# A change to a kernel

A Trainium2 kernel in Tile. Each change is traced through the code before it is run; then its result is given, and at the end why.

## The inputs

From the reference program:

~~~python
D_MODEL = 1024
BATCH = 1
SEQ = 256
DEPTH = 2
HEAD_DIM = 64
POOL_WIDTH = D_MODEL // 4
POOL_WINDOWS = (2, 4, 8, 16)
N_POOL_GROUPS = len(POOL_WINDOWS)
POOL_GROUP_DIM = POOL_WIDTH // N_POOL_GROUPS
CONV_WIDTH = (3 * D_MODEL) // 8
CONV_KERNEL = 31
SGU_WIDTH = D_MODEL - POOL_WIDTH - CONV_WIDTH
SGU_HEADS = SGU_WIDTH // HEAD_DIM
CHUNK = 128
D_MIX = POOL_WIDTH + CONV_WIDTH + SGU_WIDTH
D_IN = POOL_WIDTH + 2 * CONV_WIDTH + 2 * SGU_WIDTH
D_FF = ((8 * D_MODEL // 3 + 127) // 128) * 128
N_EXPERTS = 8
TOP_K = 2
D_FF_EXPERT = 7 * D_MODEL // 2
N_MOD = 6
EPS = 1e-6
CTX_LEN = 256
GRID_W = 64
HG_WIDTH = D_MODEL // 2
HG_DIM = 128
HG_HEADS = HG_WIDTH // HG_DIM
CHUNK_2 = 64
DA_WIDTH = D_MODEL // 4
DA_HEADS = 4
DA_V = DA_WIDTH // DA_HEADS
DA_QK = DA_V // 2
DA_QK_WIDTH = DA_HEADS * 2 * DA_QK
Q_BLOCK = 128
ROPE_THETA = 10000.0
ROPE_AXIS_DIM = DA_QK // 2
FT_WIDTH = D_MODEL // 4
FT_GROUPS = 4
MIX_WIDTH = HG_WIDTH + DA_WIDTH + FT_WIDTH
def setup_inputs(seed=0):
    out = dict(first_inputs(seed))
    for name, value in second_inputs(seed + 1).items():
        if name != "x":
            out[name + "_2"] = value
    return out
def setup_inputs(seed=0):
    import zlib
    import numpy as np
    out = dict(_drawn_inputs(seed))
    spreads = {}
    factors = {'conv_b': 5.903,
     'conv_ln_b': 4.011,
     'router_b': 4.011,
     'norm_g_2': 3.037,
     'hg_lb_logits_2': 8.0,
     'hg_onorm_2': 8.0,
     'da_subln_2': 8.0}
    for name, (base, spread) in spreads.items():
        noise = np.random.default_rng([zlib.crc32(name.encode()), seed]).standard_normal(out[name].shape)
        drawn = base * np.exp(spread * noise) if base else spread * noise
        out[name] = __import__('jax').numpy.asarray(drawn.astype(out[name].dtype))
    for name, factor in factors.items():
        out[name] = (out[name] * factor).astype(out[name].dtype)
    return out
~~~

## The kernel

This version passes the check below. Parts that the changes do not touch are left out, as marked.

~~~python
import math
from contextlib import ExitStack
import numpy as np
import concourse.bass as bass
import concourse.tile as tile
from concourse import mybir
F32 = mybir.dt.float32
F32R = mybir.dt.float32r
I32 = mybir.dt.int32
U8 = mybir.dt.uint8
AF = mybir.ActivationFunctionType
ALU = mybir.AluOpType
# ... lines 13 to 63 left out
class Task:
    def __init__(self, b, gen, res, key):
        self.b, self.gen, self.res, self.key, self.at = b, gen, res, key, None
    def step(self, n=1):
        for _ in range(n):
# ... lines 69 to 74 left out
class Builder:
    def __init__(self, tc, A, out, es, taps=None):
# ... lines 77 to 84 left out
        w = [pool(f"w{i}", n) for i, n in enumerate(W_BUFS)]
        h = [pool(f"h{i}", n) for i, n in enumerate(H_BUFS)]
        sp = [pool(f"s{i}", n) for i, n in enumerate(S_BUFS)]
        k = [pool(f"k{i}", n) for i, n in enumerate(K_BUFS)]
        g = [pool(f"g{i}", n) for i, n in enumerate(G_BUFS)]
        m = [pool(f"m{i}", n) for i, n in enumerate(M_BUFS)]
        a = [pool(f"a{i}", n, space=bass.MemoryType.PSUM) for i, n in enumerate(A_BUFS)]
        pt = [pool(f"t{i}", n, space=bass.MemoryType.PSUM) for i, n in enumerate(T_BUFS)]
        a0, a1, t0, t1, t2 = [a[0]], [a[1]], [pt[0]], [pt[1]], [pt[2]]
        s0, s1, s2, s3 = sp
        wl, hl = [w[0], w[1]] * 3 + [w[0], w[2]], [h[0], h[1]] * 2 + [h[0], h[2], h[0]]
        w1, h1, hm = [w[1]] * 3 + [w[2]], [h[1]] * 2 + [h[2]], [h[0], h[0], w[2]] + [h[0], h[0], h[2]]
# ... lines 97 to 126 left out
    def s2(self, *shape, dt=F32, pool=None):
        return self.shaped(self.tile(pool or self.R.s, 512, dt), shape)
# ... lines 129 to 138 left out
    def m1(self, w, dt=F32):
        return self.tile(self.R.m, 16, dt)[:, :w]
# ... lines 141 to 157 left out
    def tapx(self, name, xs):
        for t in range(2):
            for n in range(2):
                self.tap(f"{name}_{t}_{n}", xs[t][n])
# ... lines 162 to 170 left out
    def wparts(self, dram):
        kt, n = dram.shape[1], dram.shape[2]
        st = max(1, 1024 // n)
        for k0 in range(0, kt, st):
            ks = min(st, kt - k0)
            src = self.wload(dram[:, k0:k0 + ks])
            h, l = (self.shaped(self.htile(), (ks, n)) for _ in range(2))
            self.split(h, l, src)
            yield k0, ks, h, l
    def mm3(self, ps, lh, ll, rh, rl, first, last, start=None):
        mm = self.nc.tensor.matmul
        before = self.mark
        skip = start is not None
        i = mm(ps, lh, rh, start=start if skip else first, stop=False, skip_group_check=skip)
        if first:
# ... lines 186 to 209 left out
    def burst(self, products):
        first, *rest = products
        i = self.nc.tensor.matmul(*first[0], **first[1])
# ... lines 213 to 218 left out
    def half_rsqrt(self, h, w):
        V = self.nc.vector
        j = self.m1(w, I32)
        V.tensor_scalar(j, h.bitcast(I32), -0.5, float(0x5F3759DF - 0x400000 - 2 ** 31), op0=ALU.mult, op1=ALU.add)
        y = j.bitcast(F32)
        for _ in range(3):
            t, z = self.m1(w), self.m1(w)
# ... lines 226 to 230 left out
    def rsqrt(self, x, w, n):
        h = self.m1(w)
# ... lines 233 to 237 left out
    def rstd(self, ss):
        V, m = self.nc.vector, self.m1(8)
        h, y = m[:, 0:1], m[:, 1:2]
        V.scalar_tensor_tensor(h, ss[:, 0:1], 0.5 * EPS, ss[:, 1:2], op0=ALU.add, op1=ALU.add)
        V.tensor_scalar(y.bitcast(I32), h.bitcast(I32), -0.5, float(0x5F3759DF - 0x400000 - 2 ** 31),
# ... lines 243 to 249 left out
    def rstd_rows(self, xs):
        r = []
        for t in range(2):
            ss = self.m1(2)
# ... lines 254 to 260 left out
    def xnorm(self, xs, r, pool=None):
# ... lines 262 to 288 left out
    def norm_affine(self, xs, Aff, Bff):
        return [self.affine_split(ps, kp, Aff, Bff) for kp, ps in enumerate(self.scaled_t(xs, self.rstd_rows(xs)))]
# ... lines 291 to 377 left out
    def proj(self, *a):
        for _ in self.proj_parts(*a):
            pass
    def proj_parts(self, H, w, n, evac, kind="a"):
        ps = [self.acc(n, kind=kind) for _ in range(2)]
# ... lines 383 to 398 left out
    def ffn(self, H, gu, dn, nu, part, size=2, fine=False):
# ... lines 400 to 402 left out
        def unit(u):
            ps = [self.acc(2, 256, kind="aw") for _ in range(2)]
# ... lines 405 to 421 left out
        def down(si, n):
            sec = secs[si]
            ka, kb = 2 * sec[0], 2 * sec[-1] + 2
            ps = [self.acc(512, kind="aw") for _ in range(2)]
# ... lines 426 to 441 left out
        for kind, i in todo:
            yield from unit(i) if kind == "u" else down(*i)
            yield
    def wout(self, M, w, korder, done, both=False):
        for k in korder:
            if not isinstance(M[k], tuple):
# ... lines 448 to 451 left out
                for q, j in enumerate(ks):
# ... lines 453 to 466 left out
    def add_gated(self, xs, t, n, ps, G):
        V = self.nc.vector
        y = self.st(512)
        V.tensor_mul(y, ps, G)
        V.tensor_add(xs[t][n], y, xs[t][n])
    def mixer1(self, l, H, M):
# ... lines 473 to 484 left out
        for i in range(4):
            ps = [self.acc(256) for _ in range(2)]
# ... lines 487 to 516 left out
        def v_evac(t, ps):
            st, mv = self.m1(6), self.m1(2)
# ... lines 519 to 560 left out
        pt = [self.tp(384) for _ in range(2)]
        yn = []
        for t in range(2):
            for i in range(3):
                nc.tensor.transpose(pt[t][:, i * 128:i * 128 + 128], ys[i][:, t * 128:t * 128 + 128], idn)
            st, mv = self.m1(6), self.m1(2)
# ... lines 567 to 633 left out
    def block1_mix(self, xs, m, l):
# ... lines 635 to 638 left out
        yield from self.mixer1(l, H, M)
    def block1_out(self, xs, m, l):
        M = self.M1
        def done(n, ps):
            G = self.gate_bc(m, 2, 0, n)
            for t in range(2):
                self.add_gated(xs, t, n, ps[t], G)
        yield from self.wout(M, self.A["wout"][l], KO, done)
    def block1_ffn(self, xs, m):
# ... lines 648 to 650 left out
        G = [self.gate_bc(m, 5, 0, n) for n in range(2)]
        def part(si, nsec, t, n, ps):
            self.add_gated(xs, t, n, ps, G[n])
        yield from self.ffn(H, self.A["fgu"], self.A["fdn"], 11, part)
    def moe(self, xs, m):
# ... lines 656 to 658 left out
        keep = [self.affine_f32(ps, kp, Aff, Bff, self.xpools[0])
                for kp, ps in enumerate(self.scaled_t(xs, self.rstd_rows(xs)))]
        rw = self.pp("rw").rearrange("p (k e) -> p k e", k=8)
        rb = self.m1(8)
        nc.gpsimd.dma_start(rb, A["router_b"][0:1].to_broadcast([P, 8]))
        lg = self.m1(16).rearrange("p (t e) -> p t e", t=2)
# ... lines 665 to 669 left out
        self.hrow = [self.dram(T) for _ in range(2)]
# ... lines 671 to 682 left out
        def m28():
            return self.m1(16).rearrange("p (t e) -> p t e", t=2)
# ... lines 685 to 687 left out
        def top(v):
            mx = self.m1(2)
            V.tensor_reduce(mx, v, AX.X, ALU.max)
            c = m28()
            V.tensor_tensor(c, v, bc8(mx), op=ALU.is_ge)
            V.tensor_tensor(c, c, rev, op=ALU.mult)
            r = self.m1(2)
            V.tensor_reduce(r, c, AX.X, ALU.max)
            oh = m28()
            V.tensor_tensor(oh, rev, bc8(r), op=ALU.is_equal)
            return mx, oh
        m1_, oh1 = top(lg)
        l2 = m28()
        V.scalar_tensor_tensor(l2, oh1, -3.0e38, lg, op0=ALU.mult, op1=ALU.add)
        m2_, oh2 = top(l2)
        d = self.m1(2)
        V.tensor_sub(d, m2_, m1_)
        e2 = self.m1(2)
        S.activation(e2, d, AF.Exp)
        w1, w2 = self.m1(2), self.m1(2)
        V.tensor_scalar(w1, e2, 1.0, None, op0=ALU.add)
        V.reciprocal(w1, w1)
        V.tensor_mul(w2, e2, w1)
        cp = self.cp
        cw = cp.tile([P, 2, 8], F32, name="cw")
        sel = cp.tile([P, 2, 8], F32, name="sel")
        pos = cp.tile([P, 2, 8], F32, name="pos")
        t1 = m28()
        V.tensor_tensor(t1, oh1, bc8(w1), op=ALU.mult)
        V.tensor_tensor(cw, oh2, bc8(w2), op=ALU.mult)
        V.tensor_add(cw, cw, t1)
        V.tensor_add(sel, oh1, oh2)
        tri = self.cc("tri")
        pc = self.ms(8)
        for t in range(2):
            nc.tensor.matmul(pc, ones, sel[:, t], start=t == 0, stop=t == 1)
        n8 = self.m1(8)
        V.scalar_tensor_tensor(n8, pc, 8.0, self.cc("rev8"), op0=ALU.mult, op1=ALU.subtract)
        cnt8 = self.m1(8)
        V.tensor_copy(cnt8, pc)
        for t in range(2):
            ps = self.ms(8)
            if t:
                nc.tensor.matmul(ps, ones, sel[:, 0], start=True, stop=False)
            nc.tensor.matmul(ps, tri, sel[:, t], start=t == 0, stop=True)
            V.scalar_tensor_tensor(pos[:, t], ps, 1.0, sel[:, t], op0=ALU.add, op1=ALU.mult)
        V.tensor_scalar(pos, pos, 1.0, None, op0=ALU.subtract)
        b8 = [P, 8, 8]
        less = self.g1(64).rearrange("p (a b) -> p a b", a=8)
        V.tensor_tensor(less, n8[:, None, :].to_broadcast(b8), n8[:, :, None].to_broadcast(b8), op=ALU.is_lt)
        rank = self.m1(8)
        V.tensor_reduce(rank, less, AX.X, ALU.add)
        i8 = self.cc("iota")[:, 0:8]
        perm = self.g1(64).rearrange("p (a b) -> p a b", a=8)
        V.tensor_tensor(perm, rank[:, None, :].to_broadcast(b8), i8[:, :, None].to_broadcast(b8), op=ALU.is_equal)
        def ranked(out, v):
            j = self.g1(64).rearrange("p (a b) -> p a b", a=8)
            V.tensor_tensor(j, perm, v[:, None, :].to_broadcast(b8), op=ALU.mult)
            V.tensor_reduce(out, j, AX.X, ALU.add)
        eid = cp.tile([P, 8], I32, name="eid")
        f8 = self.m1(8)
        ranked(f8, i8)
        V.tensor_copy(eid, f8)
        caps = self.m1(8)
        V.memset(caps[:, 0:4], 64.0)
        V.memset(caps[:, 4:8], 128.0)
        c8 = self.m1(8)
        ranked(c8, cnt8)
        V.tensor_sub(c8, c8, caps)
        mx = self.m1(1)
        V.tensor_reduce(mx, c8, AX.X, ALU.max)
        V.tensor_scalar(mx, mx, 128.0, None, op0=ALU.add)
        cnt = cp.tile([P, 1], I32, name="cnt")
        V.tensor_copy(cnt, mx)
        pos_r = cp.tile([P, 2, 8], F32, name="pos_r")
        cwt = cp.tile([P, 2, 8, 2], F32, name="cwt")
        for t in range(2):
            ranked(pos_r[:, t], pos[:, t])
            ranked(cwt[:, t, :, 0], cw[:, t])
            V.tensor_copy(cwt[:, t, :, 1], self.cc("tok1")[:, t:t + 1].to_broadcast([P, 8]))
        self.tap("cw", cw)
        self.tap("pos", pos)
        G = [self.gate_bc(m, 5, 0, n) for n in range(2)]
        G2 = self.s2(512)
        for n in range(2):
# ... lines 773 to 778 stand in the diff
        nmax = nc.values_load(cnt[0:1, 0:1], min_val=0, max_val=512)
        with self.tc.If(nmax > 128):
            r, self.R = self.R, self.R0
# ... lines 782 to 788 stand in the diff
    def slots(self, pos, cwt, r, width, Dt=None):
        nc, V = self.nc, self.nc.vector
        Dt = self.s2(2, 128) if Dt is None else Dt
        i0 = self.cc("iota")[:, 0:width]
        for t in range(2):
            o = Dt[:, t]
            if width == 64:
                o = o.rearrange("p (a b) -> p a b", a=2)
                i0 = self.cc("iota")[:, None, 0:64].to_broadcast([P, 2, 64])
            V.tensor_scalar(o, i0, pos[:, t, r:r + 1], None, op0=ALU.is_equal)
        pw = self.tp(2)
        for t in range(2):
            nc.tensor.matmul(pw, Dt[:, t].bitcast(F32), cwt[:, t, r], start=t == 0, stop=t == 1)
        w = self.m1(3)
        V.tensor_copy(w[:, 0:1], pw[:, 0:1])
        V.tensor_scalar(w[:, 1:2], pw[:, 1:2], 1.0, None, op0=ALU.subtract)
        V.tensor_scalar(w[:, 2:3], pw[:, 1:2], 129.0, None, op0=ALU.subtract)
        idx = self.m1(1, I32)
        V.tensor_scalar(idx, pw[:, 1:2], 1.0, 0.0, op0=ALU.subtract, op1=ALU.max)
        return w, idx
    def rows_at(self, DT, w):
        for t in range(2):
            self.nc.vector.tensor_scalar(DT[:, t], self.cc("iota"), w[:, 1 + t:2 + t], None, op0=ALU.is_equal)
    def fetch(self, out, n, idx):
        self.nc.gpsimd.indirect_dma_start(
            out=out, out_offset=None, in_=self.hrow[n][:, :],
            in_offset=bass.IndirectOffsetOnAxis(ap=idx[:out.shape[0]], axis=0))
    def overflow(self, eids, pos, cwt, G, xs):
        nc = self.nc
        V, S, idn = nc.vector, nc.scalar, self.cc("ident")
        for r in range(8):
            gu, dn = self.expert("mgu", eids[r]), self.expert("mdn", eids[r])
            mt = self.shaped(self.htile(), (8, 128))
            DT, act = mt[:, 2:4], mt[:, 4:8]
            w, idx = self.slots(pos, cwt, r, 128, mt[:, 0:2])
            self.rows_at(DT, w)
            Xg = self.wtile()
            Xh, Xl = (self.shaped(self.tile(self.R.turn("w"), 1024, F32R), (8, 128)) for _ in range(2))
            for n in range(2):
                self.fetch(Xg[:, n * 512:n * 512 + 512], n, idx)
                ps = self.tp(4, 128)
                for q in range(4):
                    nc.tensor.transpose(ps[:, q], Xg[:, n * 512 + q * 128:n * 512 + q * 128 + 128], idn)
                self.split(Xh[:, 4 * n:4 * n + 4], Xl[:, 4 * n:4 * n + 4], ps)
            pn = [self.acc(512) for _ in range(2)]
            for u in range(14):
                ps = self.tp(512)
                for pc in range(2):
                    for k0, ks, h, l in self.wparts(gu(u, slice(None), slice(pc * 4, pc * 4 + 4))):
                        for q in range(ks):
                            k = pc * 4 + k0 + q
                            self.mm3(ps, Xh[:, k], Xl[:, k], h[:, q], l[:, q], k == 0, k == 7)
                a = self.glu_evac(ps)
                pt = self.tp(2, 128)
                for q in range(2):
                    nc.tensor.transpose(pt[:, q], a[:, q * 128:q * 128 + 128], idn)
                self.split(act[:, 0:2], act[:, 2:4], pt)
                for q, _, h, l in self.wparts(dn(slice(None), slice(2 * u, 2 * u + 2))):
                    k = 2 * u + q
                    for n in range(2):
                        sl = slice(n * 512, n * 512 + 512)
                        self.mm3(pn[n], act[:, q], act[:, 2 + q], h[:, 0, sl], l[:, 0, sl], k == 0, k == 27)
            for n in range(2):
                yy = self.shaped(self.htile(), (2, 512))
                y = self.tile(self.R.turn("w"), 1024)[:, :512]
                self.scatter(pn[n], w[:, 0:1], G[n], y, yy[:, 0], yy[:, 1], DT, xs, n)
    def scatter(self, pn, ws, G, y, yh, yl, DT, xs, n):
        nc = self.nc
        nc.vector.scalar_tensor_tensor(y, pn, ws, G, op0=ALU.mult, op1=ALU.mult)
        self.split(yh, yl, y)
        for t in range(2):
            ps = self.ms(512)
# ... lines 861 to 873 stand in the diff
            if r == 4:
                yield "alone"
            X, DT, ws = nxt
            steps = self.expert64(eids[r], X) if r < 4 else self.expert128(eids[r], X)
            for at in steps:
                if at == "next":
                    if r < 7:
                        nxt = ready(r + 1)
                elif at is None:
                    yield
                else:
                    pn = at
            if r < 4:
                y = self.s2(512)
                self.nc.vector.scalar_tensor_tensor(y, pn, ws, G2, op0=ALU.mult, op1=ALU.mult)
                for t in range(2):
                    for n in range(2):
                        ps, sl = self.ms(512), slice(64 * n, 64 * n + 64)
                        self.nc.tensor.matmul(ps, DT[sl, t], y[sl], start=True, stop=True)
                        self.nc.vector.tensor_add(xs[t][n], ps, xs[t][n])
            else:
                for n in range(2):
# ... lines 896 to 906 stand in the diff
        self.nc.scalar.copy(X, ps)
        return X
    def inputs128(self, idx):
        X = []
        for n in range(2):
            g = self.s2(512)
            self.fetch(g, n, idx)
            ps = self.transpose4(g, 4)
            hh, hl = (self.s2(4, 128, dt=F32R, pool=self.xpools[0]) for _ in range(2))
            self.split(hh, hl, ps)
            X += [(hh[:, q], hl[:, q]) for q in range(4)]
        return X
    def expert64(self, reg, X):
        nc = self.nc
        gu, dn = self.expert("mgu", reg), self.expert("mdn", reg)
        act, pn = {}, []
        def units(p):
            ps = self.acc(512)
            for c in range(2):
                todo = []
                for k0 in (4 * c, 4 * c + 2):
                    w = [self.wload(gu(2 * p + g, slice(None), slice(k0, k0 + 2))) for g in range(2)]
                    todo += [((ps[64 * g:64 * g + 64], X[:, k0 + j], w[g][:, j]),
                              dict(start=k0 + j == 0, stop=k0 + j == 7)) for j in range(2) for g in range(2)]
                self.burst(todo)
                if c == 0:
                    yield
            act[p] = self.glu_evac(ps)
        def turn(p):
            a, pt = act[p], self.tp(2, 128)
            with self.tc.issue_after(self.last.ins):
                for q in range(2):
                    nc.tensor.transpose(pt[:, q], a[:, q * 128:q * 128 + 128], self.cc("ident"))
            act[p] = self.g1().rearrange("p (a b) -> p a b", a=2)
            nc.scalar.copy(act[p], pt)
        def down(p):
            if not pn:
                pn.append(self.acc(512, kind="aw"))
            todo = []
            for i in range(4):
                g, q = divmod(i, 2)
                k = 4 * p + i
                w = self.wload(dn(slice(None), slice(k, k + 1)))
                todo += [((pn[0][64 * n:64 * n + 64], act[p][:, q, 64 * g:64 * g + 64], w[:, 0, n * 512:n * 512 + 512]),
                          dict(start=k == 0, stop=k == 27)) for n in range(2)]
            self.burst(todo)
        for p in range(7):
            yield from units(p)
            yield
            if p:
                down(p - 1)
                turn(p)
                yield
            else:
                turn(0)
            if p == 3:
                yield "next"
        down(6)
        yield pn[0]
    def expert128(self, reg, X):
        nc = self.nc
        idn = self.cc("ident")
        gu, dn = self.expert("mgu", reg), self.expert("mdn", reg)
        act, pn = {}, []
        def unit(u):
            ps = self.acc(512)
            for pc in range(2):
                for k0, ks, h, l in self.wparts(gu(u, slice(None), slice(pc * 4, pc * 4 + 4))):
                    for q in range(ks):
                        k = pc * 4 + k0 + q
                        self.mm3(ps, *X[k], h[:, q], l[:, q], k == 0, k == 7)
            a = self.glu_evac(ps)
            if u % 2 == 0:
                act[u // 2] = (self.sa(4, 128, dt=F32R), self.sa(4, 128, dt=F32R))
            ah, al = act[u // 2]
            pt = self.tp(2, 128)
            for q in range(2):
                nc.tensor.transpose(pt[:, q], a[:, q * 128:q * 128 + 128], idn)
            o = 2 * (u % 2)
            self.split(ah[:, o:o + 2], al[:, o:o + 2], pt)
        def down(p):
            if not pn:
                pn.extend(self.acc(512, kind="aw") for _ in range(2))
            ah, al = act[p]
            for k1 in (0, 2):
                for q, _, h, l in self.wparts(dn(slice(None), slice(4 * p + k1, 4 * p + k1 + 2))):
# ... lines 993 to 1015 left out
        xs = []
# ... lines 1017 to 1030 left out
    def build(self):
# ... lines 1032 to 1034 left out
        xs = self.load_x(A["x"])
# ... lines 1036 to 1048 left out
        G2, G3 = [task(self.gemv_layer(m2[l], A, "mod", l, grow(l)), self.R1, k)
                  for l, k in ((0, "fill"), (1, "lead"))]
        self.plan(xs, m, m2, sh, task, G0, G1, G2, G3)
# ... lines 1052 to 1054 left out
    def plan(self, xs, m, m2, sh, task, G0, G1, G2, G3):
# ... lines 1056 to 1062 left out
        G2.step(4)
# ... lines 1064 to 1068 left out
        for _ in range(8):
            B.step()
            G2.step()
        weave(B, (G2, 1), (G1, 1), label="ffn")
        G1.run()
        G2.run()
# ... lines 1075 to 1128 left out
    def ctx_stream(self, m2, sh):
        xc = self.load_x(self.A["ctx"])
        yield from self.stream2(xc, m2[0], 0, 1, sh[0], "ctx")
    def ctx_keys(self, m2, sh):
# ... lines 1133 to 1135 left out
        yield from self.mixer2(1, H, sh[1], None, "keys")
    def lat_stream(self, xs, m, l, sh):
        yield from self.stream2(xs, m, l, 0, sh, "lat")
# ... lines 1139 to 1147 left out
    def stream2(self, xs, m, l, i, shared, kind):
        A = self.A
# ... lines 1150 to 1153 left out
        yield from self.mixer2(l, H, shared, M, kind)
        yield "mixed"
        res = [xs]
        ss = self.m1(4).rearrange("p (t n) -> p t n", t=2)
        yg = [[None, None], [None, None]]
        def gated(t, n, y, G):
            self.sumsq(y, ss[:, t, n:n + 1])
            yg[t][n] = self.st(512)
            self.nc.vector.tensor_mul(yg[t][n], y, G)
        def done(n, ps):
            G = self.gate_bc(m, 2, i, n)
            for t in range(2):
                gated(t, n, ps[t], G)
# ... lines 1167 to 1170 left out
        yield from self.wout(M, A["wout2"][l], KO2, done, kind == "lat")
        xs = res[0]
# ... lines 1173 to 1175 left out
        ss = self.m1(4).rearrange("p (t n) -> p t n", t=2)
        ys = [[None, None], [None, None]]
        G = {}
        def part(si, nsec, t, n, ps):
# ... lines 1180 to 1184 left out
            if si == nsec - 1:
                if t == 0:
                    G[n] = self.gate_bc(m, 5, i, n)
                gated(t, n, ys[t][n], G[n])
        yield "normed"
        yield from self.ffn(H, A["f2gu"][l], A["f2dn"][l], 11, part, fine=kind == "ctx")
# ... lines 1191 to 1216 left out
    def mixer2(self, l, H, sh, M, kind):
# ... lines 1218 to 1276 left out
        on = []
# ... lines 1278 to 1320 left out
        def keys():
            KT.extend(self.sb(512) for _ in range(2))
# ... lines 1323 to 1335 left out
            sh.KT = [self.dram(P, 256) for _ in range(2)]
            sh.dv = [self.dram(P, 256) for _ in range(2)]
# ... lines 1338 to 1363 left out
        if lat:
# ... lines 1365 to 1372 left out
            def dense():
                for c, ev in ((3, ev_v), (4, ev_g)):
                    yield from self.proj_parts(H, w2[c], 512, ev)
# ... lines 1376 to 1391 left out
            for _ in attn:
                pass
            assert out
            for _ in dense:
                pass
            yield from out
            return
        else:
# ... lines 1400 to 1406 left out
            yield from attn
# ... lines 1408 to 1423 left out
        yield from self.rec_out(qT, v, gn, sh, M, lat, r)
# ... lines 1425 to 1449 left out
    def rec_levels(self, lf, qT, kT, lat):
# ... lines 1451 to 1453 left out
        for t in range(2):
# ... lines 1455 to 1467 left out
            if lat:
                pe = self.acc(4, 128, kind="e")
                pat = self.pat(t, 8 if t == 0 else 4)
                for h in range(4):
                    for i, x in enumerate(ls[t]):
# ... lines 1473 to 1475 left out
            for g in range(2):
# ... lines 1477 to 1479 left out
                for d in range(2):
                    E.append([])
                    for l0 in (0, 2):
                        e = self.wtile().rearrange("p (l h t) -> p l h t", l=2, h=4)
                        rhs = self.pat(d, i0 + l0, 2)
                        for h0 in (0, 2):
                            pe = self.acc(2, 2, 128, kind="e")
                            for h in range(2):
                                for i, x in enumerate(ls[d]):
# ... lines 1489 to 1493 left out
                for li, hb in enumerate(names):
# ... lines 1495 to 1522 left out
    def rec_out(self, qT, v, gn, sh, M, lat, parts):
# ... lines 1524 to 1542 left out
        ss = self.m1(8)
        for t in range(2):
            ps = self.acc(4, 128, kind="sc")
            for h in range(4):
                terms = [(Sd[t], v[t].rearrange("p (a b) -> p a b", a=4)),
                         (Sx[t], v[1 - t].rearrange("p (a b) -> p a b", a=4))] + inter[t]
                for i, (x, y) in enumerate(terms):
# ... lines 1550 to 1552 left out
            V.tensor_reduce(ss[:, t * 4:t * 4 + 4], sq, AX.X, ALU.add)
# ... lines 1554 to 1604 left out
    def diff_attn(self, l, qd, KT, vals, M, nk, lam_init, lat):
# ... lines 1606 to 1614 left out
        dots = self.m1(2)
        V.tensor_reduce(dots, pr.rearrange("p (a b) -> p a b", a=2), AX.X, ALU.add)
        S.activation(dots, dots, AF.Exp)
        lam = self.m1(1)
# ... lines 1619 to 1623 left out
        for qt in range(2):
            y = self.g1()
            for h in range(4):
                ps_, sums = [], self.m1(2)
                pq = [self.acc(nk, kind="sc") for _ in range(2)]
# ... lines 1629 to 1636 left out
                for mm_ in range(2):
                    ps = pq[mm_]
                    mx = self.m1(1)
                    V.tensor_reduce(mx, ps, AX.X, ALU.max, negate=True)
# ... lines 1641 to 1643 left out
                r = self.m1(2)
# ... lines 1645 to 1658 left out
            ss = self.m1(4)
            V.tensor_reduce(ss, sq.rearrange("p (a b) -> p a b", a=4), AX.X, ALU.add)
# ... lines 1661 to 1683 left out
def _constants():
# ... lines 1685 to 1703 left out
    for j, h in enumerate(LEVELS):
# ... lines 1705 to 1723 left out
    for g, w in enumerate((2, 4, 8, 16)):
# ... lines 1725 to 1811 left out
def _program(nc, shapes, taps=()):
    A = {}
    for name, (shape, dt) in shapes.items():
        A[name] = nc.dram_tensor(f"in_{name}_dram", shape, mybir.dt.from_np(dt), kind="ExternalInput").ap()
# ... lines 1816 to 1822 left out
def kernel(**inputs):
    import concourse.bacc as bacc
    from concourse.bass_utils import run_bass_kernel_spmd as run
# ... lines 1826 to 1830 left out
~~~

## The check

Each version is built for the chip and then run in the instruction-level simulator with its race detector on. The run must end, and the outputs must be finite and agree with the reference within bounds. A version can fail by a data race, a semaphore race, a deadlock, NaN or inf, wrong values, a read of memory that it has not written, or a refusal by the build. The simulator fills memory that was never written with NaN and refuses most reads of bytes that still belong to an earlier tile. Tile gives a tile its slot at its first write; tiles of one tag take their slots in the order in which the code first writes them, while other ready work may be reordered; a deadlock over slots is found when the kernel is built. The race detector takes semaphore waits and drains, with what follows from them, as order. Queue order serves between TensorE's matmuls and transposes, except in the row-tile case below; on another engine it does not order a compute instruction's write after an earlier compute instruction's read, whatever the distance. It also counts as data races, when nothing orders them, two engines on one PSUM bank and 32-partition quadrant, reads included; two matmuls from different row tiles of one tiling mode into one bank and quadrant; and two Pool instructions in which different Q7 cores both read or both write the same 16 partitions, the cores being counted from each operand's start partition. A wait on an engine's compute instruction covers its earlier compute instructions. Most reads of SBUF or PSUM bytes last written under another tensor's name are refused, padding included.

## Change 1, to the kernel above

~~~diff
--- before.py
+++ after.py
@@ -773,6 +773,8 @@
             self.late(nc.gpsimd.dma_start(G2[64 * n:64 * n + 64], m.gates[5, n][0:1].to_broadcast([64, 512])))
         pos2 = pos
         V.tensor_tensor(pos2, pos_r, caps[:, None, :].to_broadcast([P, 2, 8]), op=ALU.subtract)
+        w0, idx0 = self.slots(pos_r, cwt, 0, 64)
+        first = w0, self.gathered(idx0)
         _, eids = nc.values_load_multi_w_load_instructions(
             eid[0:1, 0:8], engines=(mybir.EngineType.SP,), min_val=0, max_val=7,
             skip_runtime_bounds_check_because="the experts' numbers in another order")
@@ -782,7 +784,7 @@
             self.overflow(eids, pos2, cwt, G, xs)
             self.R = r
         yield
-        yield from self.experts(eids, pos_r, cwt, G, G2, xs)
+        yield from self.experts(eids, pos_r, cwt, G, G2, xs, first)
     def expert(self, name, reg):
         w = self.A[name]
         return lambda *i: w[(bass.ds(reg, 1), *i)].rearrange("o p k n -> (o p) k n")
@@ -861,13 +863,14 @@
             nc.tensor.matmul(ps, DT[:, t], yh, start=True, stop=False)
             nc.tensor.matmul(ps, DT[:, t], yl, start=False, stop=True)
             nc.vector.tensor_add(xs[t][n], ps, xs[t][n])
-    def experts(self, eids, pos, cwt, G, G2, xs):
+    def experts(self, eids, pos, cwt, G, G2, xs, first):
         def ready(r):
             small = r < 4
-            w, idx = self.slots(pos, cwt, r, 64 if small else 128)
+            w, idx = (first[0], None) if r == 0 else self.slots(pos, cwt, r, 64 if small else 128)
             DT = self.s2(2, 128, dt=F32 if small else F32R)
             self.rows_at(DT, w)
-            return (self.inputs64 if small else self.inputs128)(idx), DT, w[:, 0:1]
+            X = self.inputs64(first[1] if r == 0 else self.gathered(idx)) if small else self.inputs128(idx)
+            return X, DT, w[:, 0:1]
         nxt = ready(0)
         yield
         for r in range(8):
@@ -896,11 +899,14 @@
                     yh, yl = self.st(512, dt=F32R), self.st(512, dt=F32R)
                     self.scatter(pn[n], ws, G[n], self.s2(512), yh, yl, DT, xs, n)
             yield
-    def inputs64(self, idx):
+    def gathered(self, idx):
+        gs = [self.s2(512)[:64] for _ in range(2)]
+        for n, g in enumerate(gs):
+            self.fetch(g, n, idx)
+        return gs
+    def inputs64(self, gs):
         ps = self.tp(8, 64)
-        for n in range(2):
-            g = self.s2(512)[:64]
-            self.fetch(g, n, idx)
+        for n, g in enumerate(gs):
             for q in range(4):
                 self.nc.tensor.transpose(ps[:, 4 * n + q], g[:, q * 128:q * 128 + 128], self.cc("ident")[:64, :64])
         X = self.s2(8, 64, pool=self.xpools[0])
~~~

### Trace

1. The hunks in order.
   - `moe`: after `pos2` is formed, `slots(pos_r, cwt, 0, 64)` and `gathered(idx0)` run ahead of the `If`. This adds one temporary `Dt` (s pool), one `tp(2)`, two m tiles (`w0`, `idx0`) and two gather tiles (s pool).
   - The call to `experts` gains `first`.
   - `experts.ready`: for r=0, `w` is `first[0]` and `idx` is None. For small r, `inputs64` takes gathered tiles. For r≥4, `inputs128(idx)` is kept.
   - `gathered` is new: two s2 tiles `[:64]`, then two fetches.
   - `inputs64(gs)`: loses its allocation and fetch and keeps the transposes.

2. Values and names for the hoisted `slots`. It reads `pos_r[:, t, 0:1]`, `cwt[:, t, 0]` and `iota`. `ranked(pos_r[:, t], pos[:, t])` and `ranked(cwt[:, t, :, 0], cw[:, t])` come earlier, with `tok1` copied into column 1, all for t=0 and 1. The line just above the insertion writes `pos2`, which is `pos` and not `pos_r`, so its subtraction cannot alter the argument. The old `ready(0)` received the same `pos_r`. Does `overflow` alter it in between? It is handed `pos2` and `cwt`, and its `slots` only reads them. The values match.

3. Does the gather see final rows when moved before the overflow? `fetch` reads `self.hrow[n][:, :]`. These tiles are made at `self.hrow = [self.dram(T) ...]`, with their fill in left-out lines that precede the insertion. `overflow` changes `xs` by `tensor_add(xs[t][n], ps, xs[t][n])` in `scatter`, and only reads `hrow` through `fetch`. The early read therefore returns the same rows. The order between the fill and the gather is a tracked dependency on a pool tile, as it was for the fetch in `overflow`.

4. Index and shape. At width 64, `Dt[:, t]` is viewed as `[P, 2, 64]` and `i0` as a broadcast of the same shape. So w and idx hold 64 slots, twice. `idx` is `max(pw-1, 0)`, which is 0 for an empty slot and at most 255 if `tok1` is the token number plus one, as the subtractions of 1 and 129 imply. `g` has 64 partitions, so `idx[:out.shape[0]]` is `idx[:64]`. The transposes use `ident[:64, :64]` against `g[:, q*128:q*128+128]`, giving 64 columns of `ps[:, 4n+q]`. For n=1, q=3 that is index 7 of 8. `[:64]` leaves partitions 64–127 unwritten, but every reader stays inside the slice.

5. None as an index: for r=0, `small` is true, so the expression takes `inputs64(first[1])` and never reaches `inputs128(None)` or `gathered(None)`. For r=1..3, `gathered(idx)` takes a fresh idx. For r=4..7, `inputs128(idx)` is unchanged. `rows_at(DT, w)` at r=0 reads `w0[:, 1:3]`, written by the two subtractions in `slots`. `ws` is `w0[:, 0:1]`, written by the copy.

6. Can the s pool run out around the `If`? Its depth is `S_BUFS`, left out, but the printed lines bound it. Let B be whatever s tiles live throughout (at least `G2`). In the version that passes, at `next` in expert r<3, live tiles are B, the current `DT` and the next `DT`, with one `g` needed besides. All are s2 tiles of 512 elements, F32. So at least B+3 fit.
   - Before the `If` now: B, the temporary `Dt` (released after the `pw` matmuls), `g0` and `g1`. That is at most B+3, and B+2 once `Dt` is done.
   - At `ready(0)`: B, `g0`, `g1`, `DT`. That is B+3 again. The transposes then release both.
   
   The hoist fits within that bound.

7. Is the overflow starved by two held gather tiles? Its printed lines take no s2 tile: `slots` gets `mt[:, 0:2]`, and `y` and `yy` come from w and h tiles. `glu_evac` is left out and may take some. If `R0` has the same s pool, overflow now runs with B+2 held. The small expert calls the same `glu_evac` for units 4 to 6 after `next`, with B, `DT` and the next `DT` held, which is also B+2. So nothing extra is asked. If `R0` has another pool, nothing changes.

8. The m tiles likewise. `w0` stays live across the overflow, which makes `w` and `idx` for each of its 8 trips. At `next` of an expert, the current `w` stays live while the next `w` and `idx` are made, so the demand has the same form: one held plus two, plus whatever `glu_evac` takes. Slots come from a free pool at first write, so a held tile costs one slot rather than blocking a ring. `idx0` is released after the two fetches, which do not depend on the `If`.

9. The later trips, r=1..3. Program order at `next` is now `Dt`, `DT`, `g0`, `g1`, then the transposes. Suspicion: with exactly B+3 slots, `g1` finds none while `g0` is held; is that a cycle? The slot for `g1` waits for `g0`'s release, which needs the four transposes of n=0. Those read `g0` and `ident` and write a `tp` tile; none reads `g1`. No later s2 first write stands between them, so they are ready work that may run while the second fetch waits. They may then go first, much as in the old interleaving. With one more slot the question does not arise. No cycle is visible.

10. For r=0 the transposes cannot be interleaved with the `If`, since the block is a discrete unit. Step 6 shows both gathers fit ahead of it without them, so no release is needed from the far side.

11. PSUM. `pw = self.tp(2)` is written by two matmuls, start at t=0 and stop at t=1, and its reads by V end in `slots`. It is closed before the `If`. `inputs64` still takes one `tp(8, 64)`, 512 fp32, one 2 KiB bank. Its first write is still the first transpose, so its place among `tp` tiles, after `pw`, is kept.

12. Order on the queues. The fetches are Pool-issued DMAs that wait for `idx0` from V. The transposes wait for the DMA, across the `If`. The Trainium skill's DMA page says a transfer has landed only when the full semaphore count arrives; Tile makes that wait. `G2`, loaded from gpsimd before the `If` and read by V after it, has the same shape of dependency. The two gathers write disjoint tiles and both only read `idx0`. No Pool compute instruction is added.

13. Neighbouring uses. `eids` is still loaded on SP after the insertion and does not feed `slots`. The number of yields in `moe` and `experts` is unchanged, so the weaving with other tasks keeps its counts. `first` is built under the same `self.R` that resumes after `self.R = r`.

14. Weighing. No value changes, each new read has an earlier writer under its own name, and the live tiles stay within what the small experts already need. The riskiest new access is the transposes' read of `g0` and `g1` after the `If`. It is closed by `gs` being held in its own s tiles, with B+3 at `DT = self.s2(2, 128, ...)` equal to the earlier peak. The residual doubt is slots, in the left-out pool depths and `glu_evac`, and the second gather of step 9. The forecast is a pass.

Verdict before the run: it passes the check (chance of passing: 82 in 100).

### Result

The version deadlocked.

~~~text
DeadlockException: Deadlock detected!
Tile k0t6725_27278 (needed by I-27279, InstDMACopy from kernel.py::1615) is waiting for a slot of tag 'k0' of pool 'k0' (bufs=4); all of that tag's slots are held by k0t6510_26322, k0t6511_26326, k0t6545_26460, k0t6546_26462.
Tile m0t1743_8404 (needed by I-8397, BassTileConditionalBlock from kernel.py::782) is waiting for a slot of tag 'm0' of pool 'm0' (bufs=8); only 1 of that tag's slots is held (by m0t1737_8352), but this control-flow block can't start until as many are free as its body uses.
Tile h1t4392_18261 (needed by I-18263, InstTensorCopy from kernel.py::259) is waiting for a slot of tag 'h1' of pool 'h1' (bufs=2); all of that tag's slots are held by h1t4376_18189, h1t4377_18190.
Tile w1t4429_18437 (needed by I-18438, InstDMACopy from kernel.py::167) is waiting for a slot of tag 'w1' of pool 'w1' (bufs=3); all of that tag's slots are held by w1t4391_18259, w1t4400_18309, w1t4420_18387.
If the tiles on a line above must be live at the same time, raise bufs= for their tag or give some of them another tag.
  line 1834, in kernel: _program(nc, {k: (v.shape, v.dtype) for k, v in a.items()})
  line 1824, in _program: with tile.TileContext(nc, schedule_with_timeline_sim=True) as tc:
~~~

## Trying a fix

The message's second line is the fault: the block at line 782 cannot start while m0t1737_8352 holds one of the 8 slots of m0. Counting the tiles forward from 1737 gives w0, idx0, g0, g1, then the overflow's mt and pw, and 1743 as its first w. So 1737 is w0, and 1743 is what the block needs. The overflow makes w and idx eight times, 16 m tiles, so its body claims all 8 slots. `first = w0, ...` keeps w0 until `rows_at` and `ws` after the block: each waits for the other. The k0, h1 and w1 lines are likely followers. A repair must carry w0's three columns outside m0. The tile `sel` is dead once `pos` is formed, and using it costs no space. G2 already crosses the block in the gathers' pool.

~~~diff
--- before.py
+++ after.py
@@ -775,5 +775,6 @@
         V.tensor_tensor(pos2, pos_r, caps[:, None, :].to_broadcast([P, 2, 8]), op=ALU.subtract)
         w0, idx0 = self.slots(pos_r, cwt, 0, 64)
-        first = w0, self.gathered(idx0)
+        V.tensor_copy(sel[:, 0, 0:3], w0)
+        first = sel[:, 0], self.gathered(idx0)
         _, eids = nc.values_load_multi_w_load_instructions(
             eid[0:1, 0:8], engines=(mybir.EngineType.SP,), min_val=0, max_val=7,
~~~

The copy is w0's only reader and does not depend on the block, so both w0 and idx0 release their m0 slots before it starts. Tile orders the copy after the earlier reads of `sel`, and the later readers use only columns 0 to 2. The remaining risk is the two gather tiles held across the block, or the left-out depth of their pool. G2's passage through the same block makes a second slot fault unlikely, so a pass is expected. Chance of passing: 83 in 100.

The patched version passed the check.

The pass confirms that `w0` alone kept the block from starting, and that the other three waits were followers; the patched version was not run on a chip. The patch cures the fault for the check. It keeps both early gathers and gives up no part of the change, adding one Vector copy. Carrying the columns outside `m0` is not the only possible repair, as "must" in the try has it: the columns could also be made again with `slots` after the block, with only the early gathers kept ahead of it. By the same reasoning a `cp` tile of its own for the three columns should serve, at the cost of some space. Neither was run.

## Why change 1 failed

A Tile `If` is scheduled as one unit, and by the message's own wording it starts only when as many slots of a tag are free as its body uses. A tile that is written before the block and last read behind it therefore counts against all that the body takes of that tag.

Before the change, the `w` and `idx` of rank 0 were made in `ready(0)`, after the block, so neither was live at its entry.

On a chip. The build stops while the instructions are being ordered, so no program exists and nothing reaches a chip.

The trace in hindsight. Step 8 failed: "a held tile costs one slot rather than blocking a ring", with demand of "one held plus two". It counted tiles live at one moment inside the overflow, as if the body allocated from whatever was left, and so never set the held tile against the block's whole use of the tag.

Step 10 quoted the "discrete unit" rule but applied it only to the transposes and the gather tiles, not to the slots that the block needs at entry; its "no release is needed from the far side" holds for the gather tiles, but the same question was not asked of `w0`, whose release does lie on the far side. Step 7 used the same live-tile reasoning for the s pool. The patched version keeps both early gathers and passes, so the conclusion stands there, but the argument does not hold for a block entry. `G2`, already held across the block, was the better evidence.

Step 14 placed the main risk in the transposes' read of `g0` and `g1`; the tile that mattered was `w0`. Its doubt over slots was right in kind.

To carry over. When a tile is first written ahead of a Tile `If` and last read behind the block, count its held slot against all slots of the tag that the block's body uses, not against the tiles live at once inside it.
